# A change to a kernel

A Trainium2 kernel in Tile for eight cores. Each change is traced through the code before it is run; then its result is given, and at the end why.

## The inputs

From the reference program:

~~~python
D_MODEL = 2048
BATCH = 1
SEQ = 256
DEPTH = 1
HEAD_DIM = 64
N_HEADS_TOTAL = D_MODEL // HEAD_DIM
MIX_WIDTH = N_HEADS_TOTAL * HEAD_DIM
N_NSA_HEADS = N_HEADS_TOTAL // 2
N_FOX_HEADS = N_HEADS_TOTAL - N_NSA_HEADS
NSA_GQA = 4
N_NSA_KV = N_NSA_HEADS // NSA_GQA
CMP_BLOCK = 32
CMP_STRIDE = 16
CMP_HIDDEN = 2 * HEAD_DIM
SLC_BLOCK = 64
SLC_TOP_N = 16
WINDOW = 512
Q_BLOCK = 128
SLC_Q_BLOCK = 64
REL_BUCKETS = 32
REL_MAX_DIST = 128
N_GROUPS = 4
EXPERTS_PER_GROUP = 8
N_EXPERTS = N_GROUPS * EXPERTS_PER_GROUP
EXPERT_TOP_K = 2
EXPERT_FF = D_MODEL // 4
NORM_EPS = 1e-6
NEG_INF = -1e30
FORCE_BONUS = 1e4
NSA_Q_COLS = N_NSA_HEADS * HEAD_DIM
NSA_KV_COLS = N_NSA_KV * HEAD_DIM
NSA_GATE_COLS = N_NSA_HEADS * 3
FOX_COLS = N_FOX_HEADS * HEAD_DIM
IN_SPLIT_SIZES = (NSA_Q_COLS,) + (NSA_KV_COLS,) * 6 + (NSA_GATE_COLS, FOX_COLS, FOX_COLS, FOX_COLS, N_FOX_HEADS)
IN_COLS = sum(IN_SPLIT_SIZES)
kernel_name = 'hybrid_nsa_fox_hmoe'
~~~

The reference program's inputs, by name, type and shape, before any split over the cores:

~~~text
x: bfloat16 [1, 256, 2048]
attn_norm_w: bfloat16 [1, 2048]
w_in: bfloat16 [1, 2048, 5696]
cmp_pe_k: bfloat16 [1, 32, 64]
cmp_pe_v: bfloat16 [1, 32, 64]
cmp_k_w1: bfloat16 [1, 2048, 128]
cmp_k_w2: bfloat16 [1, 128, 64]
cmp_v_w1: bfloat16 [1, 2048, 128]
cmp_v_w2: bfloat16 [1, 128, 64]
rel_bias_table: bfloat16 [32, 16]
fox_forget_b: bfloat16 [1, 16]
nsa_out_norm_w: bfloat16 [1, 1024]
fox_out_norm_w: bfloat16 [1, 1024]
w_out: bfloat16 [1, 2048, 2048]
ffn_norm_w: bfloat16 [1, 2048]
router_group_w: bfloat16 [1, 2048, 4]
router_group_b: bfloat16 [1, 4]
router_expert_w: bfloat16 [1, 2048, 32]
router_expert_b: bfloat16 [1, 32]
expert_w_gate: bfloat16 [1, 32, 2048, 512]
expert_w_up: bfloat16 [1, 32, 2048, 512]
expert_w_down: bfloat16 [1, 32, 512, 2048]
final_norm_w: bfloat16 [2048]
~~~

## The kernel

This version passes the check below. Parts that the changes do not touch are left out, as marked.

~~~python
import ml_dtypes
import numpy as np
import concourse.bass as bass
from concourse import mybir
AF = mybir.ActivationFunctionType
ALU = mybir.AluOpType
AX = mybir.AxisListType
f32 = mybir.dt.float32
bf = mybir.dt.bfloat16
f16 = mybir.dt.float16
u16 = mybir.dt.uint16
u32 = mybir.dt.uint32
CORES = ("core_a", "core_b", "hbm")
GROUPS = [list(range(8))]
# ... lines 15 to 17 left out
CAP = 64
# ... lines 19 to 27 left out
def bucket_onehot():
    t = np.zeros((33, 512), np.float32)
    for k in range(512):
        d = 255 - k
        b = 32 if d < 0 else max(i for i, s in enumerate(BUCKET_START) if d >= s)
        t[b, k] = 1.0
    return t.astype(ml_dtypes.bfloat16)
def kernel(tc, ins, outs, dump=None):
    nc = tc.nc
    pid = nc.partition_id()
    role = pid % 2
    grp = pid // 2
    V, A, P, T, SP = nc.vector, nc.scalar, nc.gpsimd, nc.tensor, nc.sync
    win = ins["w_in"][0].rearrange("(k p) n -> p k n", p=128)
    xin = ins["x"][0].rearrange("(b p) d -> p b d", p=128)
    KB = 1024
    SLOT = 16 * KB
    LATE = 4 * SLOT
    sync_dep = mybir.DependencyInfo(mybir.DependencyClass.Sync, mybir.DependencyReason.DATA)
    order_dep = mybir.DependencyInfo(mybir.DependencyClass.NoSync, mybir.DependencyReason.DATA)
    class Paced:
        def __init__(self, depth, after=()):
# ... lines 50 to 62 stand in the diff
        return ins[name][0, e].rearrange("(k p) n -> p k n", p=128)
    with tc.sbuf_pool(name="big", bufs=1) as big, tc.sbuf_pool(name="keep", bufs=1) as kp, \
            tc.sbuf_pool(name="work", bufs=2) as wk, tc.psum_pool(name="ps", bufs=2) as ps:
        def bank(tag, bufs, dtype=f32, cols=None):
            cols = cols or (512 if dtype == f32 else 1024)
            return ps.tile([128, cols], dtype, tag=tag, bufs=bufs, name=tag)
# ... lines 69 to 71 left out
        P.affine_select(out=idf[:], in_=ones[:], pattern=[[1, 128]], compare_op=ALU.is_equal, fill=0.0, base=0, channel_multiplier=-1)
        idb = kp.tile([128, 128], bf, name="idb")
        V.tensor_copy(idb[:], idf[:])
        tab = kp.tile([33, 16], bf, name="tab")
        V.memset(tab[32:33, :], NEG)
        A.dma_start(out=tab[0:32, :], in_=ins["rel_bias_table"][:, :])
# ... lines 78 to 80 left out
        P.dma_start(out=pe[:, 0, :], in_=ins["cmp_pe_k"][0].rearrange("(k l) d -> k (l d)", l=2))
        P.dma_start(out=pe[:, 1, :], in_=ins["cmp_pe_v"][0].rearrange("(k l) d -> k (l d)", l=2))
        w2k = kp.tile([128, 2, 64], bf, name="w2k")
        w2v = kp.tile([128, 64], bf, name="w2v")
        for i in range(2):
            P.dma_start(out=w2k[:, i, :], in_=ins["cmp_k_w2"][0])
        P.dma_start(out=w2v[:], in_=ins["cmp_v_w2"][0])
# ... lines 88 to 95 stand in the diff
        tab4 = kp.tile([33, 4], bf, name="tab4")
        V.tensor_copy(tab4[:], tab[:, bass.ds(grp * 4, 4)])
        fps = bank("m", 2)
# ... lines 99 to 101 left out
        scr = nc.dram_tensor("bias_rows", [4, 512], bf)
        P.dma_start(out=scr[:, :], in_=frow[:])
        vps = bank("m", 2, bf)
        T.transpose(vps[:, 0:32], vrow[:], idb[0:32, 0:32])
# ... lines 106 to 116 stand in the diff
                k = k4 * 4 + kk
                for b in range(2):
                    T.transpose(tp[:, kk * 256 + b * 128: kk * 256 + b * 128 + 128], xb[:, b, k * 128:(k + 1) * 128], idb[:])
            for kk in range(4):
                k = k4 * 4 + kk
                if k4 < 1 or kk % 2 == 0:
                    V.tensor_scalar(out=xT[:, k, :], in0=tp[:, kk * 256:(kk + 1) * 256], scalar1=vT[:, k:k + 1], scalar2=None, op0=ALU.mult)
                else:
                    A.activation(out=xT[:, k, :], in_=tp[:, kk * 256:(kk + 1) * 256], func=AF.Copy, scale=vT[:, k:k + 1])
# ... lines 126 to 128 left out
        P.memset(nhalf[:], -0.5)
        def rsqrt_mean(out, ss, n, w):
            V.tensor_scalar(out=out, in0=ss, scalar1=1.0 / n, scalar2=EPS, op0=ALU.mult, op1=ALU.add)
            parts = out.shape[0]
            P.tensor_tensor(out=out, in0=out, in1=nhalf[0:parts, 0:w], op=ALU.pow)
# ... lines 134 to 140 stand in the diff
            T.matmul(rps[:, b * 128:(b + 1) * 128], ones[:], diag[:, b, :], start=True, stop=True)
        rbc = kp.tile([128, 256], f32, name="rbc")
        V.tensor_copy(rbc[:], rps[:, 0:256])
        rbcb = kp.tile([128, 256], bf, name="rbcb")
        V.memset(rbcb[:], 0.0)
        rbq = kp.tile([128, 256], f32, name="rbq")
# ... lines 147 to 157 stand in the diff
                v = wview(nme, e)
                stream += [(t[:, 2 * i:2 * i + 2, :], v[:, 2 * i:2 * i + 2, :]) for i in range(8)]
        wdv = ins["expert_w_down"][0].rearrange("e (c p) n -> p (e c) n", p=128)
        c0 = 0
        for w in wdp:
            cw = w.shape[2]
            for c in range(0, 16, 1024 // cw):
                stream.append((w[:, c:c + 1024 // cw, :], wdv[:, c:c + 1024 // cw, c0:c0 + cw]))
            c0 += cw
        EARLY = 32
        def proj_T(pst, lhs):
            for k in range(16):
                T.matmul(pst[:, 0:256], lhs(k), xT[:, k, :], start=k == 0, stop=k == 15)
# ... lines 171 to 178 stand in the diff
                paced(o, i)
# ... lines 180 to 186 stand in the diff
            V.tensor_reduce(out=nm[:, 1:2], in_=S[:, 0:256], axis=AX.X, op=ALU.max, negate=True)
            V.tensor_reduce(out=nm[:, 0:1], in_=S[:, 256:384], axis=AX.X, op=ALU.max, negate=True)
            A.activation(out=pr[:, 0:256], in_=S[:, 0:256], func=AF.Exp, bias=nm[:, 1:2], accum_out=su[:, 1:2])
            A.activation(out=pr[:, 256:384], in_=S[:, 256:384], func=AF.Exp, bias=nm[:, 0:1], accum_out=su[:, 0:1])
        def scaled_transpose(pr, gs, i, on_dve):
            dg = wk.tile([128, 2, 128], f16, name="dg", bufs=4)
            for b in range(2):
                V.tensor_scalar(out=dg[:, b, :], in0=idh[:], scalar1=gs[:, b:b + 1], scalar2=None, op0=ALU.mult)
            pt = bank("pt", 2)
# ... lines 196 to 202 stand in the diff
                A.copy(pts[:], pt[:, 0:384])
            return pts
        def pv_T(O, j, hh, v0, v1, pts, start, stop):
            rows = slice(64 * hh, 64 * hh + 64)
# ... lines 207 to 213 stand in the diff
            for b in range(2):
                T.matmul(sps[:, b:b + 1], sq[:, b * 128:(b + 1) * 128], ones[:, 0:1], start=True, stop=True)
            V.tensor_copy(pay[:, 256:260].bitcast(f32), sps[:, 0:2])
        def warm(n, after=None):
            wp = bank("m", 2)
            for i in range(n):
                m = T.matmul(wp[:, 0:256], idb[:], rbcb[:], start=True, stop=True)
                if after is not None and i == 0:
                    tc.add_manual_dep(m.ins, after.ins.name, sync_dep, reason="warm up")
# ... lines 223 to 228 stand in the diff
            V.tensor_tensor(out=kkT[0:64, :], in0=pst[0:64, 0:256], in1=rbc[0:64, :], op=ALU.mult)
            V.memset(kkT[64:128, 255:256], 0.0)
            V.tensor_tensor(out=kkT[64:128, 0:255], in0=pst[64:128, 1:256], in1=rbc[64:128, 1:256], op=ALU.mult)
            peps = bank("m", 2, bf)
            T.transpose(peps[:, 0:16], pe[:, i, :], idb[0:16, 0:16])
            peT = wk.tile([128, 16], bf, name=f"peT{i}", bufs=1)
            V.tensor_copy(peT[:], peps[:, 0:16])
            yield
            hps = bank("m", 2)
            kv = kkT[:].rearrange("p (c s) -> p c s", s=16)
            for kk in range(16):
                c0, s0 = (0, 2 * kk) if kk < 8 else (1, 2 * kk - 16)
                T.matmul(hps[:, 0:15], w1[:, kk, :], kv[:, c0:c0 + 15, s0], start=kk == 0, stop=False)
                T.matmul(hps[:, 0:15], w1[:, kk, :], peT[:, kk:kk + 1].to_broadcast([128, 15]), start=False, stop=kk == 15)
            hs = wk.tile([128, 15], f32, name=f"hs{i}", bufs=1)
            A.activation(out=hs[:], in_=hps[:, 0:15], func=AF.Exp, scale=-1.0)
            V.tensor_scalar(out=hs[:], in0=hs[:], scalar1=1.0, scalar2=None, op0=ALU.add)
            V.reciprocal(hs[:], hs[:])
            hid = wk.tile([128, 15], f16, name=f"hid{i}", bufs=1)
# ... lines 248 to 253 stand in the diff
        nwf = kp.tile([128, 2], f32, name="nwf")
        with tc.If(role < 1) as cond:
# ... lines 256 to 282 stand in the diff
            V.memset(bc[:], NEG)
            val = wk.tile([128, 1], f32, name="val", bufs=1)
            P.affine_select(out=val[:], in_=ones[:, 0:1], pattern=[[0, 1]], compare_op=ALU.is_ge, fill=0.0, base=-31, channel_multiplier=1)
            kcz = wk.tile([128, 2, 15], f16, name="kcz", bufs=1)
            V.memset(kcz[:], 0.0)
            pc = wk.tile([128, 8, 16], f16, name="pc", bufs=1)
            V.memset(pc[:], 0.0)
            V.tensor_copy(nwf[:], nw[:])
            ksw = [wk.tile([128, 256], f16, name=f"ksw{i}", bufs=1) for i in range(2)]
            for i in range(2):
# ... lines 293 to 304 stand in the diff
                j, hh = h // 2, h % 2
                rows = slice(64 * hh, 64 * hh + 64)
                kT = ksw[(hh + br) % 2]
                S = bank("s", 3)
                T.matmul(S[:, 0:256], anti[:], TT[:, h, :], start=True, stop=False)
                T.matmul(S[:, 256:384], anti[:], TT[:, h, 128:256], start=False, stop=False)
                T.matmul(S[:, 0:256], qT[rows, j, 128:256], kT[rows, 0:256], start=False, stop=False)
                T.matmul(S[:, 256:384], qT[rows, j, 0:128], kT[rows, 0:128], start=False, stop=True)
                exp_rows(S, prs[:, i, :], su[:, i, :])
            gl = wk.tile([128, 2, 12], f32, name="gl", bufs=1)
            for b in range(2):
                pst = bank("pt", 2)
                proj_tok(pst, wG, 12, b)
                V.tensor_scalar(out=gl[:, b, :], in0=pst[:, 0:12], scalar1=rstd[:, b:b + 1], scalar2=None, op0=ALU.mult)
            ig = wk.tile([128, 2, 12], f32, name="ig", bufs=1)
# ... lines 320 to 322 left out
            gs = wk.tile([128, 4, 2, 2], f32, name="gs", bufs=1)
            def norms(h):
# ... lines 325 to 327 left out
                V.reciprocal(g, g)
            pts = [None] * 8
            def turn(i):
                pts[i] = scaled_transpose(prs[:, i, :], gs[:, i // 2, i % 2, :], i, i % 4 == 3)
            comp = compress_hidden(wkc, w1k, 0)
            scores(0)
            scores(1)
            next(comp)
            norms(0)
            scores(2)
            hid = next(comp)
# ... lines 339 to 341 left out
            cps = bank("m", 2)
            T.matmul(cps[:, 0:15], w2k[:].rearrange("p a b -> p (a b)"), hid[:], start=True, stop=True)
            for hh in range(2):
                V.tensor_copy(kcz[64 * hh:64 * hh + 64, hh, :], cps[64 * hh:64 * hh + 64, 0:15])
            turn(1)
            scores(4)
            scp = bank("m", 2)
            scv = scp[:, 0:256].rearrange("p (hh j b c) -> p hh j b c", hh=2, b=2, c=32)[:, :, :, :, 0:16]
            for hh in range(2):
                for j in range(2):
                    h = 2 * j + hh
                    sl = scv[:, hh, j]
                    T.matmul(sl[:, 1, 0:14], anti[:], TT[:, h, 31:31 + 16 * 14].rearrange("p (c s) -> p c s", s=16)[:, :, 0], start=True, stop=False)
                    T.matmul(sl[:, 1, 14:15], anti[:], TT[:, h, 255:256], start=False, stop=False)
                    T.matmul(sl[:, 1, 0:15], qT[:, j, 128:256], kcz[:, hh, :], start=False, stop=True)
                    T.matmul(sl[:, 0, 0:6], anti[:], TT[:, h, 159:159 + 16 * 6].rearrange("p (c s) -> p c s", s=16)[:, :, 0], start=True, stop=False)
                    T.matmul(sl[:, 0, 6:7], anti[:], TT[:, h, 255:256], start=False, stop=False)
                    T.matmul(sl[:, 0, 7:15], idb[:], bc[:], start=False, stop=False)
                    T.matmul(sl[:, 0, 0:15], qT[:, j, 0:128], kcz[:, hh, :], start=False, stop=True)
# ... lines 361 to 364 left out
            sc = wk.tile([128, 8, 15], f32, name="sc", bufs=1)
            mc = wk.tile([128, 8], f32, name="mc", bufs=1)
            V.tensor_reduce(out=mc[:], in_=scx, axis=AX.X, op=ALU.max)
            V.tensor_tensor(out=sc[:], in0=scx, in1=mc[:].unsqueeze(2).to_broadcast([128, 8, 15]), op=ALU.subtract)
# ... lines 369 to 375 stand in the diff
                V.tensor_scalar(out=vv[:, b, :], in0=pst[:, 0:128], scalar1=rstd[:, b:b + 1], scalar2=None, op0=ALU.mult)
            load_more(ld)
            V.tensor_reduce(out=mc[:], in_=sc[:], axis=AX.X, op=ALU.add)
            mcv = mc[:].rearrange("p (hh j b) -> p hh j b", hh=2, b=2)
            ic = ig[:].rearrange("p b (j hh r) -> p hh j b r", hh=2, r=3)
            V.tensor_scalar(out=mc[:], in0=mc[:], scalar1=1e-30, scalar2=None, op0=ALU.max)
            for hh in range(2):
                V.tensor_tensor(out=mcv[:, hh], in0=mcv[:, hh], in1=ic[:, hh, :, :, 0], op=ALU.mult)
            V.reciprocal(mc[:], mc[:])
# ... lines 385 to 390 left out
            pcp = bank("m", 2, f16)
# ... lines 392 to 398 left out
            for h in (0, 1):
                for br in range(2):
                    pv_T(O, h // 2, h % 2, vv[:, 0, 64 * br:64 * br + 64], vv[:, 1, 64 * br:64 * br + 64], pts[2 * h + br], br == 0 and h < 2, False)
            for h in (2, 3):
                for br in range(2):
                    pv_T(O, h // 2, h % 2, vv[:, 0, 64 * br:64 * br + 64], vv[:, 1, 64 * br:64 * br + 64], pts[2 * h + br], br == 0 and h < 2, False)
        with cond.Else():
            nw2 = wk.tile([128, 2], bf, name="nw2", bufs=1)
            SP.dma_start(out=nw2[:], in_=ins["fox_out_norm_w"][0, bass.ds(grp * 256, 256)].rearrange("(j p) -> p j", p=128))
# ... lines 408 to 453 stand in the diff
            A.activation(out=az[:], in_=az[:], func=AF.Ln, bias=1.0)
            V.tensor_scalar(out=z[:], in0=z[:], scalar1=-1.0, scalar2=0.0, op0=ALU.mult, op1=ALU.max)
            V.tensor_tensor(out=z[:], in0=z[:], in1=az[:], op=ALU.add)
# ... lines 457 to 500 stand in the diff
        P.iota(iof[:], pattern=[[1, 32]], base=0, channel_multiplier=0, allow_small_or_imprecise_dtypes=True)
        iog = kp.tile([128, 32], f32, name="iog")
        P.iota(iog[:], pattern=[[1, 4], [0, 8]], base=0, channel_multiplier=0, allow_small_or_imprecise_dtypes=True)
        iol = kp.tile([128, 4], f32, name="iol")
        V.tensor_copy(iol[:], iof[:, bass.ds(pid * 4, 4)])
        us = kp.tile([128, 128], f32, name="us")
        P.affine_select(out=us[:], in_=ones[:], pattern=[[1, 128]], compare_op=ALU.is_gt, fill=0.0, base=0, channel_multiplier=-1)
# ... lines 508 to 517 left out
        ei = kp.tile([128, 2, 8], u32, name="ei")
        eif = kp.tile([128, 2, 2], f32, name="eif")
        s16 = kp.tile([128, 16], f32, name="s16")
# ... lines 521 to 528 stand in the diff
            for b in range(2):
                P.tensor_copy(selr[:, j, b, 32 * j + 16 * b:32 * j + 16 * b + 16], s16[:])
                P.tensor_copy(selh[:, j, b, 32 * j + 16 * b:32 * j + 16 * b + 16], ids[:])
        blk = kp.tile([128, 128], f32, name="blk")
        V.tensor_reduce(out=blk[:, 0:32], in_=idf[:].rearrange("q (j t) -> q t j", t=32), axis=AX.X, op=ALU.add)
        for j in range(1, 4):
            V.tensor_copy(blk[:, 32 * j:32 * j + 32], blk[:, 0:32])
        rest = Paced(4, arm_last)
        rv = kp.tile([16, 8, 64], f16, name="rv")
# ... lines 538 to 549 stand in the diff
            with tc.collective(replica_groups=GROUPS, shared_outs=[d for d, _ in pairs], sems=len(pairs)) as cc:
# ... lines 551 to 558 stand in the diff
        P.dma_start(out=xsl[:], in_=xin[:, :, bass.ds(pid * 256, 256)])
        fns = kp.tile([128, 2], bf, name="fns")
        P.dma_start(out=fns[:], in_=ins["ffn_norm_w"][0, bass.ds(pid * 256, 256)].rearrange("(j p) -> p j", p=128))
# ... lines 562 to 564 left out
        P.dma_start(out=wrb[:, :, 0:4], in_=ins["router_group_w"][0].rearrange("(c p) n -> p c n", p=128))
        P.dma_start(out=wrb[:, :, 4:36], in_=ins["router_expert_w"][0].rearrange("(c p) n -> p c n", p=128))
        wrf = kp.tile([128, 2, 36], f32, name="wrf")
        V.tensor_copy(wrf[:], wrb[:])
        rbias = kp.tile([128, 36], bf, name="rbias")
        P.dma_start(out=rbias[:, 0:4], in_=ins["router_group_b"][:, :].to_broadcast([128, 4]))
        P.dma_start(out=rbias[:, 4:36], in_=ins["router_expert_b"][:, :].to_broadcast([128, 32]))
        for o, i in stream[EARLY + 8:]:
            rest(o, i)
        st = kp.tile([128, 2, 2], f32, name="st")
        sta = kp.tile([128, 2, 2], f32, name="sta")
        for t, r in ((sta, r1a), (st, r1b)):
            V.tensor_reduce(out=t[:], in_=r[:, :, 256:260].bitcast(f32).rearrange("p (g r) b -> p r b g", r=2), axis=AX.X, op=ALU.add)
        V.tensor_tensor(out=st[:], in0=st[:], in1=sta[:], op=ALU.add)
# ... lines 579 to 585 left out
        hps2 = [bank("s", 3) for b in range(2)]
        for j, r1 in ((0, r1a), (1, r1b)):
            for b in range(2):
                for r in range(2):
                    for n, R in enumerate(range(r, 8, 2)):
                        ch = (R + j) if r == 0 else (R + 7 + j)
                        T.matmul(hps2[b][:, r * 256:(r + 1) * 256], r1[:, R, b * 128:b * 128 + 128], wout[:, ch, :],
                                 start=j == 0 and r == 0 and n == 0, stop=j == 1 and r == 1 and n == 3)
        for b in range(2):
# ... lines 595 to 597 left out
            htp = bank("pt", 2)
            for c in range(2):
                T.transpose(htp[:, c * 128:(c + 1) * 128], hsl[:, b, c * 128:(c + 1) * 128], idf[:])
            jk = wk.tile([128, 256], bf, name="jk")
# ... lines 602 to 604 left out
            lps = bank("m", 2)
            for c in range(2):
                T.matmul(lps[:, 0:36], hwT[:, c, b * 128:(b + 1) * 128], wrf[:, c, :], start=c == 0, stop=c == 1)
            V.tensor_copy(plog[:, b, 0:36], lps[:, 0:36])
        V.tensor_copy(pay2[:], hsl[:].rearrange("p b c -> p (b c)"))
        rl = kp.tile([128, 8, 80], f32, name="rl")
        r2 = kp.tile([128, 8, 512], bf, name="r2")
        share([(rl[:], plog[:].rearrange("p b f -> p (b f)")), (r2[:], pay2[:])])
        tot = kp.tile([128, 2, 40], f32, name="tot")
        tsum = V.tensor_reduce(out=tot[:].rearrange("p b f -> p (b f)"), in_=rl[:].rearrange("p r f -> p f r"), axis=AX.X, op=ALU.add)
# ... lines 615 to 630 left out
        V.tensor_tensor(out=EM[:], in0=EM[:], in1=EL[:], op=ALU.add)
# ... lines 632 to 641 left out
        pps = bank("m", 2)
# ... lines 643 to 646 left out
        V.tensor_scalar(out=sel1[:], in0=sel[:], scalar1=-1000.0, scalar2=1000.0, op0=ALU.mult, op1=ALU.add)
        V.tensor_tensor(out=pos[:], in0=pps[:, 0:8].rearrange("p (b e) -> p b e", b=2), in1=sel1[:], op=ALU.add)
        G = kp.tile([128, 2, 4, CAP], bf, name="G")
        Gr = kp.tile([128, 2, 4, CAP], f16, name="Gr")
# ... lines 651 to 655 left out
        for k2 in range(8):
            gp = bank("s", 3)
            for i in range(2):
                for b in range(2):
                    xg_last = T.matmul(gp[:, i * 256:(i + 1) * 256], r2[:, k2, b * 256 + i * 128: b * 256 + i * 128 + 128], Gr[:, b, :, :].rearrange("p e s -> p (e s)"), start=b == 0, stop=b == 1)
# ... lines 661 to 667 left out
        V.tensor_tensor(out=ge[:], in0=LG[:, :, 0:4], in1=g8[:, :, 0:1].to_broadcast([128, 2, 4]), op=ALU.subtract)
        A.activation(out=ge[:], in_=ge[:], func=AF.Exp)
        pg = kp.tile([128, 2], f32, name="pg")
        V.tensor_reduce(out=pg[:], in_=ge[:], axis=AX.X, op=ALU.add)
        wt = kp.tile([128, 2, 2], f32, name="wt")
        V.tensor_tensor(out=wt[:, :, 1], in0=e8[:, :, 1], in1=e8[:, :, 0], op=ALU.subtract)
        A.activation(out=wt[:, :, 1], in_=wt[:, :, 1], func=AF.Exp)
        V.scalar_tensor_tensor(out=wt[:, :, 0], in0=wt[:, :, 1], scalar=1.0, in1=pg[:], op0=ALU.add, op1=ALU.mult)
        V.reciprocal(wt[:, :, 0], wt[:, :, 0])
        V.tensor_tensor(out=wt[:, :, 1], in0=wt[:, :, 1], in1=wt[:, :, 0], op=ALU.mult)
# ... lines 678 to 681 left out
        V.tensor_tensor(out=cwl[:], in0=cwl[:], in1=sel1[:], op=ALU.add)
        for b in range(2):
            P.tensor_tensor(out=Gc[:, b, :, :], in0=G[:, b, :, :], in1=cwl[:, b, :].unsqueeze(2).to_broadcast([128, 4, CAP]), op=ALU.mult)
        GT = kp.tile([128, 2, 256], bf, name="GT")
        gtp = bank("m", 2, bf)
        for pr in range(2):
            for b in range(2):
                t = T.transpose(gtp[:, pr * 256 + b * 128: pr * 256 + b * 128 + 128], Gc[:, b, 2 * pr:2 * pr + 2, :].rearrange("p e s -> p (e s)"), idb[:])
                tc.add_manual_dep(t.ins, xg_last.ins.name, order_dep, reason="gather first")
        V.tensor_copy(GT[:].rearrange("p a t -> p (a t)"), gtp[:, 0:512])
        he = kp.tile([128, 4, 4, CAP], bf, name="he")
        for e in range(4):
            gu = bank("s", 3)
            for half, w in enumerate((wg[e], wu[e])):
# ... lines 696 to 699 left out
            sg = wk.tile([128, 4 * CAP], f32, name="sg")
            A.activation(out=sg[:], in_=gu[:, 0:4 * CAP], func=AF.Silu)
            V.tensor_tensor(out=he[:, e, :, :].rearrange("p f s -> p (f s)"), in0=sg[:], in1=gu[:, 4 * CAP:8 * CAP], op=ALU.mult)
        send = big.tile([128, 2, 2048], bf, name="send", offset=3 * SLOT)
        fwb = big.tile([128, 512], bf, name="fwb", offset=3 * SLOT + 8 * KB)
        for j in range(4):
# ... lines 706 to 719 stand in the diff
                    yp = bank("pt", 2)
# ... lines 721 to 727 stand in the diff
                sl = slice(j * 512 + c0, j * 512 + c0 + cw)
                for b in range(2):
                    op = bank("m", 2)
                    for pr in range(2):
                        T.matmul(op[:, 0:cw], GT[:, pr, b * 128:(b + 1) * 128], ysb[pr][:, 0:cw], start=pr == 0, stop=pr == 1)
                    if b == 0:
# ... lines 734 to 747 stand in the diff
        for i in range(2):
            c = slice(256 * i, 256 * i + 256)
            A.activation(out=jk2[:], in_=zp[:, c], func=AF.Square, accum_out=zss[:, i:i + 1])
            V.tensor_tensor(out=zw[:, c], in0=zp[:, c], in1=fwb[:, c], op=ALU.mult)
        zsp = bank("m", 2)
# ... lines 753 to 756 left out
        V.reciprocal(zr[:], zr[:])
        fin = big.tile([128, 512], bf, name="fin", offset=5 * SLOT + 2 * KB)
        V.tensor_scalar(out=fin[:], in0=zw[:], scalar1=zr[:], scalar2=None, op0=ALU.mult)
        allo = big.tile([128, 8, 512], bf, name="allo", offset=5 * SLOT + 4 * KB)
# ... lines 761 to 765 left out
~~~

## The check

Each version is built for the chip and then run in the instruction-level simulator with its race detector on. The run must end, and the outputs must be finite and agree with the reference within bounds. A version can fail by a data race, a semaphore race, a deadlock, NaN or inf, wrong values, a read of memory that it has not written, or a refusal by the build. The simulator fills memory that was never written with NaN and refuses most reads of bytes that still belong to an earlier tile. Tile gives a tile its slot at its first write; tiles of one tag take their slots in the order in which the code first writes them, while other ready work may be reordered; a deadlock over slots is found when the kernel is built.

## Change 1, to the kernel above

~~~diff
--- before.py
+++ after.py
@@ -50,13 +50,11 @@
             self.depth, self.sent, self.after = depth, [], after
         def __call__(self, out, in_):
             d = SP.dma_start(out=out, in_=in_)
-            for a in self.after:
-                tc.add_manual_dep(d.ins, a.ins.name, sync_dep, reason="bulk load order")
-            self.after = ()
-            if self.sent:
-                tc.add_manual_dep(d.ins, self.sent[-1].ins.name, order_dep, reason="bulk load order")
-            if len(self.sent) >= self.depth:
-                tc.add_manual_dep(d.ins, self.sent[-self.depth].ins.name, sync_dep, reason="bulk load pacing")
+            n = len(self.sent)
+            for a in ([self.sent[-1]] if n else [p.sent[-1] for p in self.after]):
+                tc.add_manual_dep(d.ins, a.ins.name, order_dep, reason="bulk load order")
+            for a in ([self.sent[-self.depth]] if n >= self.depth else [p.sent[n - self.depth] for p in self.after]):
+                tc.add_manual_dep(d.ins, a.ins.name, sync_dep, reason="bulk load pacing")
             self.sent.append(d)
             return d
     def wview(name, e):
@@ -88,8 +86,18 @@
         vrow = kp.tile([32, 128], bf, name="vrow")
         A.dma_start(out=vrow[0:16, :], in_=ins["attn_norm_w"][0].rearrange("(r c) -> r c", c=128))
         A.dma_start(out=vrow[16:32, :], in_=ins["ffn_norm_w"][0].rearrange("(r c) -> r c", c=128))
-        slot4 = big.tile([128, 8192], bf, name="slot4", offset=LATE)
-        xb = slot4[:, 0:4096].rearrange("p (b d) -> p b d", b=2)
+        arena = big.tile([128, 5 * SLOT // 2], bf, name="arena", offset=LATE)
+        def late(shape, dtype, off):
+            n = int(np.prod(shape[1:])) * mybir.dt.size(dtype) // 2
+            v = arena[0:shape[0], off // 2:off // 2 + n]
+            if dtype != bf:
+                v = v.bitcast(dtype)
+            if len(shape) == 3:
+                v = v.rearrange("p (a b) -> p a b", a=shape[1])
+            elif len(shape) == 4:
+                v = v.rearrange("p (a b c) -> p a b c", a=shape[1], b=shape[2])
+            return v
+        xb = late([128, 2, 2048], bf, 0)
         for hf in range(2):
             for b in range(2):
                 SP.dma_start(out=xb[:, b, hf * 1024:(hf + 1) * 1024], in_=xin[:, b, hf * 1024:(hf + 1) * 1024])
@@ -106,11 +114,11 @@
         vT = kp.tile([128, 32], f32, name="vT")
         V.tensor_copy(vT[:], vps[:, 0:32])
         ss = kp.tile([128, 2, 2], f32, name="ss")
-        junk = big.tile([128, 1024], bf, name="junk", offset=LATE + 16 * KB)
+        junk = late([128, 1024], bf, 16 * KB)
         for hf in range(2):
             for b in range(2):
                 A.activation(out=junk[:], in_=xb[:, b, hf * 1024:(hf + 1) * 1024], func=AF.Square, accum_out=ss[:, b, hf:hf + 1])
-        xT = slot4[:, 4096:8192].bitcast(f16).rearrange("p (k t) -> p k t", k=16)
+        xT = late([128, 16, 256], f16, 8 * KB)
         for k4 in range(4):
             tp = bank("s", 3, bf)
             for kk in range(4):
@@ -134,7 +142,7 @@
         rstd = kp.tile([128, 2], f32, name="rstd")
         V.tensor_reduce(out=rstd[:], in_=ss[:], axis=AX.X, op=ALU.add)
         rsqrt_mean(rstd[:], rstd[:], 2048, 2)
-        diag = big.tile([128, 2, 128], f32, name="diag", offset=LATE + 20 * KB)
+        diag = late([128, 2, 128], f32, 20 * KB)
         rps = bank("m", 2)
         for b in range(2):
             V.tensor_scalar(out=diag[:, b, :], in0=idf[:], scalar1=rstd[:, b:b + 1], scalar2=None, op0=ALU.mult)
@@ -147,11 +155,12 @@
         V.tensor_scalar(out=rbq[:], in0=rbc[:], scalar1=0.125, scalar2=None, op0=ALU.mult)
         pay1a = kp.tile([128, 260], f16, name="pay1a")
         pay1b = kp.tile([128, 260], f16, name="pay1b")
-        wout = big.tile([128, 16, 256], bf, name="wout", offset=LATE + 63 * KB)
-        wg = [slot4[:].rearrange("p (k n) -> p k n", k=16) if e == 2 else big.tile([128, 16, 512], bf, name=f"wg{e}", offset=(2 * e) * SLOT) for e in range(4)]
-        wu = [big.tile([128, 16, 512], bf, name=f"wu{e}", offset=(2 * e + 1) * SLOT) for e in range(4)]
-        wdp = [big.tile([128, 16, w], bf, name=f"wd{n}", offset=o) for n, (w, o) in enumerate(
-            ((512, 8 * SLOT), (512, 0), (512, SLOT), (256, 2 * SLOT), (256, 2 * SLOT + 8 * KB)))]
+        wout = late([128, 16, 256], bf, 63 * KB)
+        def slot(i):
+            return late([128, 16, 512], bf, (i - 4) * SLOT) if i >= 4 else big.tile([128, 16, 512], bf, name=f"slot{i}", offset=i * SLOT)
+        wg, wu = zip(*[(slot(2 * e), slot(2 * e + 1)) for e in range(4)])
+        wdp = [late([128, 16, 512], bf, 4 * SLOT)] + [big.tile([128, 16, w], bf, name=f"wd{n}", offset=o) for n, w, o in (
+            (1, 512, 0), (2, 512, SLOT), (3, 256, 2 * SLOT), (4, 256, 2 * SLOT + 8 * KB))]
         stream = []
         for e in range(4):
             for t, nme in ((wg[e], "expert_w_gate"), (wu[e], "expert_w_up")):
@@ -171,8 +180,6 @@
         def proj_tok(pst, w, n, b):
             for k in range(16):
                 T.matmul(pst[:, 0:n], xT[:, k, b * 128:(b + 1) * 128], w[:, k, 0:n], start=k == 0, stop=k == 15)
-        def late(shape, dtype, name, off):
-            return big.tile(shape, dtype, name=name, offset=LATE + off)
         def load_rest(paced):
             paced(wout[:], ins["w_out"][0].rearrange("(k p) n -> p k n", p=128))
             for o, i in stream[:EARLY]:
@@ -180,7 +187,7 @@
         def load_more(paced):
             for o, i in stream[EARLY:EARLY + 8]:
                 paced(o, i)
-            arm_last.append(paced.sent[-1])
+            arm_last.append(paced)
         arm_last = []
         def exp_rows(S, pr, su):
             nm = wk.tile([128, 2], f32, name="nm", bufs=4)
@@ -196,7 +203,7 @@
             T.matmul(pt[:, 0:128], pr[:, 256:384], dg[:, 0, :], start=True, stop=True)
             T.matmul(pt[:, 128:256], pr[:, 0:128], dg[:, 1, :], start=True, stop=True)
             T.matmul(pt[:, 256:384], pr[:, 128:256], dg[:, 1, :], start=True, stop=True)
-            pts = late([128, 384], f16, f"pts{i}", 40 * KB + 768 * i)
+            pts = late([128, 384], f16, 40 * KB + 768 * i)
             if on_dve:
                 V.tensor_copy(pts[:], pt[:, 0:384])
             else:
@@ -207,7 +214,7 @@
             T.matmul(O[rows, j * 256:(j + 1) * 256], v0, pts[:, 0:256], start=start, stop=False)
             T.matmul(O[rows, j * 256 + 128:(j + 1) * 256], v1, pts[:, 256:384], start=False, stop=stop)
         def finish_heads(O, nw, j):
-            pay, sq = (pay1a, pay1b)[j], late([128, 256], f32, f"sqT{j}", (20 + j) * KB)
+            pay, sq = (pay1a, pay1b)[j], late([128, 256], f32, (20 + j) * KB)
             A.activation(out=sq[:], in_=O[:, j * 256:(j + 1) * 256], func=AF.Square)
             V.tensor_scalar(out=pay[:, 0:256], in0=O[:, j * 256:(j + 1) * 256], scalar1=nw[:, j:j + 1], scalar2=None, op0=ALU.mult)
             sps = bank("m", 2)
@@ -223,6 +230,7 @@
         idh = kp.tile([128, 128], f16, name="idh")
         V.tensor_copy(idh[:], idf[:])
         def compress_hidden(w, w1, i):
+            V.tensor_copy(w[:, :, 64:128], w[:, :, 0:64])
             pst = bank("pt", 2)
             proj_T(pst, lambda k: w[:, k, :])
             kkT = wk.tile([128, 256], f16, name=f"kkT{i}", bufs=1)
@@ -248,6 +256,12 @@
             V.tensor_tensor(out=hid[:], in0=hs[:], in1=hps[:, 0:15], op=ALU.mult)
             yield hid
         O = bank("o", 1)
+        UU = late([128, 384], bf, 57344)
+        MM = late([128, 256], bf, 61184)
+        qT2 = late([128, 2, 256], f16, 59136)
+        kT2 = late([128, 2, 256], f16, 60160)
+        vf = late([128, 2, 256], f16, 58112)
+        nlb = late([128, 16, 128], bf, 51200)
         payv = kp.tile([16, 64], f16, name="payv")
         V.memset(payv[:], 0.0)
         pcT = kp.tile([16, 4, 256], f16, name="pcT")
@@ -256,27 +270,26 @@
             nw = wk.tile([128, 2], bf, name="nw", bufs=1)
             SP.dma_start(out=nw[:], in_=ins["nsa_out_norm_w"][0, bass.ds(grp * 256, 256)].rearrange("(j p) -> p j", p=128), )
             ld = Paced(4)
-            wkc = late([128, 16, 128], bf, "wkc", 24 * KB)
-            w1k = late([128, 16, 128], bf, "w1k", 32 * KB)
-            wq = late([128, 16, 256], bf, "wq", 40 * KB)
-            wC = late([128, 16, 192], bf, "wC", 48 * KB)
-            wD = late([128, 16, 128], bf, "wD", 54 * KB)
-            wG = late([128, 16, 12], bf, "wG", 28 * KB)
-            TT = late([128, 4, 256], bf, "TT", 60 * KB)
+            wkc = late([128, 16, 128], bf, 24 * KB)
+            w1k = late([128, 16, 128], bf, 32 * KB)
+            wq = late([128, 16, 256], bf, 40 * KB)
+            wC = late([128, 16, 192], bf, 48 * KB)
+            wD = late([128, 16, 128], bf, 54 * KB)
+            wG = late([128, 16, 12], bf, 28 * KB)
+            TT = late([128, 4, 256], bf, 60 * KB)
             ld(wC[:, :, 0:64], win[:, :, bass.ds(grp * 64 + 1536, 64)])
             ld(wC[:, :, 64:128], win[:, :, bass.ds(grp * 64 + 2048, 64)])
             ld(wq[:], win[:, :, bass.ds(grp * 256, 256)])
-            ld(TT[:], bass.AP(scr, 0, [[1, 128], [512, 4], [1, 256]]))
             ld(wG[:], win[:, :, bass.ds(grp * 12 + 2560, 12)])
             ld(wkc[:, :, 0:64], win[:, :, bass.ds(grp * 64 + 1024, 64)])
+            ld(TT[:], bass.AP(scr, 0, [[1, 128], [512, 4], [1, 256]]))
             ld(w1k[:], ins["cmp_k_w1"][0].rearrange("(k p) n -> p k n", p=128))
             ld(wD[:, :, 0:64], win[:, :, bass.ds(grp * 64 + 1792, 64)])
             ld(wD[:, :, 64:128], win[:, :, bass.ds(grp * 64 + 2304, 64)])
             load_rest(ld)
             V.tensor_copy(wC[:, :, 128:192], wC[:, :, 0:64])
-            V.tensor_copy(wkc[:, :, 64:128], wkc[:, :, 0:64])
             anti = wk.tile([128, 128], bf, name="anti", bufs=1)
-            af = late([128, 128], f32, "af", 24064)
+            af = late([128, 128], f32, 24064)
             P.affine_select(out=af[:], in_=ones[:], pattern=[[1, 128]], compare_op=ALU.is_equal, fill=0.0, base=-127, channel_multiplier=1)
             V.tensor_copy(anti[:], af[:])
             bc = wk.tile([128, 8], bf, name="bc", bufs=1)
@@ -293,12 +306,12 @@
                 pst = bank("s", 3)
                 proj_T(pst, lambda k: wC[:, k, 64 * i:64 * i + 128])
                 V.tensor_tensor(out=ksw[i][:], in0=pst[:, 0:256], in1=rbc[:], op=ALU.mult)
-            qT = late([128, 2, 256], f16, "qT", 21504)
+            qT = late([128, 2, 256], f16, 21504)
             for j in range(2):
                 pst = bank("s", 3)
                 proj_T(pst, lambda k: wq[:, k, 128 * j:128 * j + 128])
                 V.tensor_tensor(out=qT[:, j, :], in0=pst[:, 0:256], in1=rbq[:], op=ALU.mult)
-            prs = late([128, 8, 384], f16, "prs", 48 * KB)
+            prs = late([128, 8, 384], f16, 48 * KB)
             su = wk.tile([128, 8, 2], f32, name="su", bufs=1)
             def scores(i):
                 h, br = i // 2, i % 2
@@ -369,7 +382,7 @@
             A.activation(out=sc[:], in_=sc[:], func=AF.Exp)
             turn(3)
             scores(6)
-            vv = late([128, 2, 128], f16, "vv", 22528)
+            vv = late([128, 2, 128], f16, 22528)
             for b in range(2):
                 pst = bank("pt", 2)
                 proj_tok(pst, wD, 128, b)
@@ -408,46 +421,41 @@
             fbb = wk.tile([128, 4], bf, name="fbb", bufs=1)
             SP.dma_start(out=fbb[:], in_=ins["fox_forget_b"][:, bass.ds(grp * 4, 4)].to_broadcast([128, 4]))
             ld = Paced(4)
-            wq2 = late([128, 16, 256], bf, "wq2", 24 * KB)
-            wk2 = late([128, 16, 256], bf, "wk2", 32 * KB)
-            wv2 = late([128, 16, 260], bf, "wv2", 40 * KB)
-            wvc = late([128, 16, 128], bf, "wvc", 16 * KB)
-            w1v = late([128, 16, 128], bf, "w1v", 20 * KB)
+            wq2 = late([128, 16, 256], bf, 24 * KB)
+            wk2 = late([128, 16, 256], bf, 32 * KB)
+            wv2 = late([128, 16, 260], bf, 40 * KB)
+            wvc = late([128, 16, 128], bf, 16 * KB)
+            w1v = late([128, 16, 128], bf, 20 * KB)
             ld(wq2[:], win[:, :, bass.ds(grp * 256 + 2608, 256)])
             ld(wk2[:], win[:, :, bass.ds(grp * 256 + 3632, 256)])
             ld(wv2[:, :, 256:260], win[:, :, bass.ds(grp * 4 + 5680, 4)])
             ld(wv2[:, :, 0:256], win[:, :, bass.ds(grp * 256 + 4656, 256)])
             ld(wvc[:, :, 0:64], win[:, :, bass.ds(grp * 64 + 1280, 64)])
             ld(w1v[:], ins["cmp_v_w1"][0].rearrange("(k p) n -> p k n", p=128))
-            V.tensor_copy(wvc[:, :, 64:128], wvc[:, :, 0:64])
             load_rest(ld)
             V.tensor_copy(nwf[:], nw2[:])
-            uf = late([128, 128], f32, "uf", 62208)
+            uf = late([128, 128], f32, 62208)
             P.affine_select(out=uf[:], in_=ones[:], pattern=[[1, 128]], compare_op=ALU.is_ge, fill=0.0, base=0, channel_multiplier=-1)
-            UU = late([128, 384], bf, "UU", 57344)
             V.memset(UU[:], 1.0)
             V.tensor_copy(UU[:, 0:128], uf[:])
             V.tensor_copy(UU[:, 256:384], uf[:])
-            zf = late([128, 128], f32, "zf", 61696)
+            zf = late([128, 128], f32, 61696)
             V.memset(zf[:], 0.0)
             P.affine_select(out=zf[:], in_=zf[:], pattern=[[-1, 128]], compare_op=ALU.is_ge, fill=NEG, base=0, channel_multiplier=1)
-            MM = late([128, 256], bf, "MM", 61184)
             V.tensor_copy(MM[:, 0:128], zf[:])
             V.tensor_copy(MM[:, 128:256], zf[:])
-            qT2 = late([128, 2, 256], f16, "qT2", 59136)
-            kT2 = late([128, 2, 256], f16, "kT2", 60160)
             for dst, w, r in ((qT2, wq2, rbq), (kT2, wk2, rbc)):
                 for j in range(2):
                     pst = bank("s", 3)
                     proj_T(pst, lambda k: w[:, k, 128 * j:128 * j + 128])
                     V.tensor_tensor(out=dst[:, j, :], in0=pst[:, 0:256], in1=r[:], op=ALU.mult)
-            vf = late([128, 2, 256], f16, "vf", 58112)
             z = wk.tile([128, 2, 4], f32, name="z", bufs=1)
             for b in range(2):
                 pst = bank("s", 3)
                 proj_tok(pst, wv2, 260, b)
                 V.tensor_scalar(out=vf[:, b, :], in0=pst[:, 0:256], scalar1=rstd[:, b:b + 1], scalar2=None, op0=ALU.mult)
                 V.scalar_tensor_tensor(out=z[:, b, :], in0=pst[:, 256:260], scalar=rstd[:, b:b + 1], in1=fbb[:], op0=ALU.mult, op1=ALU.add)
+            comp = compress_hidden(wvc, w1v, 1)
             az = wk.tile([128, 2, 4], f32, name="az", bufs=1)
             V.scalar_tensor_tensor(out=az[:], in0=z[:], scalar=-1.0, in1=z[:], op0=ALU.mult, op1=ALU.max)
             A.activation(out=az[:], in_=az[:], func=AF.Exp, scale=-1.0)
@@ -457,44 +465,13 @@
             nl = wk.tile([128, 2, 2, 4], bf, name="nl", bufs=1)
             V.tensor_copy(nl[:, 0, :, :], z[:])
             V.tensor_tensor(out=nl[:, 1, :, :], in0=z[:], in1=nl[:, 0, :, :], op=ALU.subtract)
-            nlb = late([128, 16, 128], bf, "nlb", 51200)
             V.tensor_copy(nlb[:], nl[:].rearrange("p i b h -> p (i b h)").unsqueeze(2).to_broadcast([128, 16, 128]))
-            prs2 = late([128, 4, 384], f16, "prs2", 24 * KB)
-            su2 = wk.tile([128, 4, 2], f32, name="su2", bufs=1)
-            gs2 = wk.tile([128, 4, 2], f32, name="gs2", bufs=1)
-            O2 = O
-            def scores2(h):
-                j, hh = h // 2, h % 2
-                rows = slice(64 * hh, 64 * hh + 64)
-                S = bank("s", 3)
-                T.matmul(S[:, 0:384], nlb[:, h, :], UU[:], start=True, stop=False)
-                T.matmul(S[:, 0:384], nlb[:, 8 + h, :], UU[:], start=False, stop=False)
-                T.matmul(S[:, 128:256], nlb[:, 4 + h, :], UU[:, 0:128], start=False, stop=False)
-                T.matmul(S[:, 128:256], nlb[:, 12 + h, :], UU[:, 0:128], start=False, stop=False)
-                T.matmul(S[:, 128:384], idb[:], MM[:], start=False, stop=False)
-                T.matmul(S[:, 0:256], qT2[rows, j, 128:256], kT2[rows, j, 0:256], start=False, stop=False)
-                T.matmul(S[:, 256:384], qT2[rows, j, 0:128], kT2[rows, j, 0:128], start=False, stop=True)
-                exp_rows(S, prs2[:, h, :], su2[:, h, :])
-                V.tensor_scalar(out=gs2[:, h, :], in0=su2[:, h, :], scalar1=1e-30, scalar2=None, op0=ALU.max)
-                V.reciprocal(gs2[:, h, :], gs2[:, h, :])
-            def attend2(h):
-                pts = scaled_transpose(prs2[:, h, :], gs2[:, h, :], h, h % 2 == 1)
-                pv_T(O2, h // 2, h % 2, vf[:, 0, h * 64:(h + 1) * 64], vf[:, 1, h * 64:(h + 1) * 64], pts, True, True)
-            comp = compress_hidden(wvc, w1v, 1)
-            scores2(0)
-            scores2(1)
             next(comp)
             load_more(ld)
-            scores2(2)
-            attend2(0)
             hid = next(comp)
-            scores2(3)
-            attend2(1)
             cps = bank("m", 2)
             T.matmul(cps[0:15, 0:64], hid[:], w2v[:], start=True, stop=True)
             V.tensor_copy(payv[0:15, :], cps[0:15, 0:64])
-            attend2(2)
-            attend2(3)
         io = kp.tile([128, CAP], f32, name="io")
         P.iota(io[:], pattern=[[1, CAP]], base=0, channel_multiplier=0, allow_small_or_imprecise_dtypes=True)
         iof = kp.tile([128, 32], f32, name="iof")
@@ -521,8 +498,12 @@
         V.tensor_reduce(out=s16[:], in_=idf[:].rearrange("q (r p) -> q p r", p=16), axis=AX.X, op=ALU.add)
         selr = kp.tile([128, 4, 2, 128], bf, name="selr")
         selh = kp.tile([128, 4, 2, 128], bf, name="selh")
-        P.memset(selr[:], 0.0)
-        P.memset(selh[:], 0.0)
+        d = P.memset(selr[:], 0.0)
+        for p in arm_last:
+            tc.add_manual_dep(d.ins, p.sent[-1].ins.name, sync_dep, reason="off the arms' way")
+        d = P.memset(selh[:], 0.0)
+        for p in arm_last:
+            tc.add_manual_dep(d.ins, p.sent[-1].ins.name, sync_dep, reason="off the arms' way")
         ids = kp.tile([128, 16], bf, name="ids")
         V.tensor_copy(ids[:], idb[:, bass.ds(pid * 16, 16)])
         for j in range(4):
@@ -538,12 +519,40 @@
         with tc.collective(replica_groups=GROUPS, shared_outs=[rv[:]], sems=1) as cc:
             inc = cc.remote_dma_broadcast_einops(rv[:], payv[:], remote_sem=cc.sems[0], repeat="R p f -> S p R f")
             cc.wait_inc(cc.sems[0], inc, acquire=[rv[:]])
-        with tc.If(role < 1):
+        with tc.If(role < 1) as cond:
             vc = wk.tile([16, 64], f16, name="vc", bufs=1)
             V.tensor_copy(vc[:], rv[:, bass.ds(grp * 2 + 1, 1), :].rearrange("p o d -> p (o d)"))
             for h in range(4):
                 j, hh = h // 2, h % 2
                 T.matmul(O[64 * hh:64 * hh + 64, j * 256:(j + 1) * 256], vc[:], pcT[:, h, :], start=False, stop=j == 1)
+        with cond.Else():
+            prs2 = late([128, 4, 384], f16, 24 * KB)
+            su2 = wk.tile([128, 4, 2], f32, name="su2", bufs=1)
+            gs2 = wk.tile([128, 4, 2], f32, name="gs2", bufs=1)
+            O2 = O
+            def scores2(h):
+                j, hh = h // 2, h % 2
+                rows = slice(64 * hh, 64 * hh + 64)
+                S = bank("s", 3)
+                T.matmul(S[:, 0:384], nlb[:, h, :], UU[:], start=True, stop=False)
+                T.matmul(S[:, 0:384], nlb[:, 8 + h, :], UU[:], start=False, stop=False)
+                T.matmul(S[:, 128:256], nlb[:, 4 + h, :], UU[:, 0:128], start=False, stop=False)
+                T.matmul(S[:, 128:256], nlb[:, 12 + h, :], UU[:, 0:128], start=False, stop=False)
+                T.matmul(S[:, 128:384], idb[:], MM[:], start=False, stop=False)
+                T.matmul(S[:, 0:256], qT2[rows, j, 128:256], kT2[rows, j, 0:256], start=False, stop=False)
+                T.matmul(S[:, 256:384], qT2[rows, j, 0:128], kT2[rows, j, 0:128], start=False, stop=True)
+                exp_rows(S, prs2[:, h, :], su2[:, h, :])
+                V.tensor_scalar(out=gs2[:, h, :], in0=su2[:, h, :], scalar1=1e-30, scalar2=None, op0=ALU.max)
+                V.reciprocal(gs2[:, h, :], gs2[:, h, :])
+            def attend2(h):
+                pts = scaled_transpose(prs2[:, h, :], gs2[:, h, :], h, h % 2 == 1)
+                pv_T(O2, h // 2, h % 2, vf[:, 0, h * 64:(h + 1) * 64], vf[:, 1, h * 64:(h + 1) * 64], pts, True, True)
+            scores2(0)
+            scores2(1)
+            for h in range(4):
+                if h < 2:
+                    scores2(h + 2)
+                attend2(h)
         for j in range(2):
             finish_heads(O, nwf, j)
         def share(pairs, **kw):
@@ -551,8 +560,8 @@
                 incs = [cc.remote_dma_broadcast_einops(d, x, remote_sem=q, repeat="R p f -> S p R f") for (d, x), q in zip(pairs, cc.sems)]
                 for (d, _), q, inc in zip(pairs, cc.sems, incs):
                     cc.wait_inc(q, inc, acquire=[d])
-        r1a = late([128, 8, 260], f16, "r1a", 71 * KB)
-        r1b = late([128, 8, 260], f16, "r1b", 71 * KB + 4160)
+        r1a = late([128, 8, 260], f16, 71 * KB)
+        r1b = late([128, 8, 260], f16, 71 * KB + 4160)
         share([(r1a[:].bitcast(u16), pay1a[:].bitcast(u16)), (r1b[:].bitcast(u16), pay1b[:].bitcast(u16))])
         warm(8)
         xsl = kp.tile([128, 2, 256], bf, name="xsl")
@@ -706,14 +715,10 @@
             P.dma_start(out=fwb[32 * j:32 * j + 32, :], in_=ins["final_norm_w"][j * 512:(j + 1) * 512].unsqueeze(0).to_broadcast([32, 512]))
         pieces = [(0, 0, 512), (1, 0, 512), (2, 0, 512), (3, 0, 256), (3, 256, 256)]
         zp = bank("o", 1)
-        r3 = [big.tile([128, 2, cw], bf, name=f"r3_{n}", offset=4 * SLOT + n * 2 * KB) for n, (j, c0, cw) in enumerate(pieces)]
-        with tc.collective(replica_groups=GROUPS, shared_outs=[r[:] for r in r3], sems=len(pieces)) as cc:
+        parts = [(0, 4, 0, 1792), (4, 5, 1792, 256)]
+        r3 = [big.tile([128, 2, w], bf, name=f"r3_{n}", offset=4 * SLOT + n * 8 * KB) for n, (_, _, _, w) in enumerate(parts)]
+        with tc.collective(replica_groups=GROUPS, shared_outs=[r[:] for r in r3], sems=2) as cc:
             incs = []
-            def arrive(n):
-                j, c0, cw = pieces[n]
-                cc.wait_inc(cc.sems[n], incs[n], acquire=[r3[n][:]])
-                for b in range(2):
-                    T.matmul(zp[:, c0:c0 + cw], selr[:, j, b, :], r3[n][:, b, :], start=False, stop=n == len(pieces) - 1 and b == 1)
             for n, (j, c0, cw) in enumerate(pieces):
                 ysb = []
                 for pr in range(2):
@@ -721,7 +726,7 @@
                     for ee in range(2):
                         e = 2 * pr + ee
                         for f in range(4):
-                            T.matmul(yp[64 * ee:64 * ee + 64, 0:cw], he[:, e, f, :], wdp[n][:, e * 4 + f, :], start=f == 0, stop=f == 3)
+                            last = T.matmul(yp[64 * ee:64 * ee + 64, 0:cw], he[:, e, f, :], wdp[n][:, e * 4 + f, :], start=f == 0, stop=f == 3)
                     y1 = wk.tile([128, 512], bf, name="y1", bufs=3)
                     A.copy(y1[:, 0:cw], yp[:, 0:cw])
                     ysb.append(y1)
@@ -734,14 +739,20 @@
                         V.tensor_copy(send[:, b, sl], op[:, 0:cw])
                     else:
                         A.copy(send[:, b, sl], op[:, 0:cw])
-                incs.append(cc.remote_dma_broadcast_einops(r3[n][:], send[:, :, sl], remote_sem=cc.sems[n], rearrange="R (S p) b f -> S (R p) b f"))
                 if n == 0:
                     for k in range(8):
                         for b in range(2):
-                            T.matmul(zp[:, (k % 2) * 256:(k % 2) * 256 + 256], selh[:, k // 2, b, :], r2[:, k, b * 256:(b + 1) * 256], start=k == 0 and b == 0, stop=False)
-                else:
-                    arrive(n - 1)
-            arrive(len(pieces) - 1)
+                            t = T.matmul(zp[:, (k % 2) * 256:(k % 2) * 256 + 256], selh[:, k // 2, b, :], r2[:, k, b * 256:(b + 1) * 256], start=k == 0 and b == 0, stop=False)
+                            tc.add_manual_dep(t.ins, last.ins.name, order_dep, reason="off the gather's way")
+                for q, (_, p1, first, w) in enumerate(parts):
+                    if n == p1 - 1:
+                        incs.append(cc.remote_dma_broadcast_einops(r3[q][:], send[:, :, first:first + w], remote_sem=cc.sems[q], rearrange="R (S p) b f -> S (R p) b f"))
+            for q, (p0, p1, first, w) in enumerate(parts):
+                cc.wait_inc(cc.sems[q], incs[q], acquire=[r3[q][:]])
+                for j, c0, cw in pieces[p0:p1]:
+                    o = j * 512 + c0 - first
+                    for b in range(2):
+                        T.matmul(zp[:, c0:c0 + cw], selr[:, j, b, :], r3[q][:, b, o:o + cw], start=False, stop=q == 1 and b == 1)
         zss = kp.tile([128, 2], f32, name="zss")
         jk2 = wk.tile([128, 256], bf, name="jk2", bufs=1)
         zw = big.tile([128, 512], f32, name="zw", offset=5 * SLOT)
~~~

### Trace

1. Hunks in order.
 - `Paced`: a successor's first four loads pace against the predecessors' last four.
 - `arena`, 5*SLOT = 81920 B per partition at LATE, replaces `slot4` and every separate late tile; `late` now returns views of it. `xb`, `junk`, `xT`, `diag` become views.
 - `wout`, `wg`, `wu`, `wdp`: slots 4 to 8 become views, slots 0 to 3 remain tiles.
 - `load_more` appends the `Paced` object itself. `pts`, `sq` and the arm buffers lose their names.
 - `compress_hidden` gains the 64-column copy.
 - `UU`, `MM`, `qT2`, `kT2`, `vf`, `nlb` are named before the If.
 - NSA arm: the `TT` load moves. Fox arm: attention moves to the Else of the second If.
 - `selr` and `selh` memsets get sync deps.
 - `r1a` and `r1b` become views.
 - Tail: five exchanges become two, `r3` is two tiles, `selh` matmuls get an order dep, arrivals move to the end.

2. `Paced`. For `ld`, `after` is `()`: n=0 gives two empty lists, n=1 orders on `sent[-1]`, n=4 syncs on `sent[-4]`, the first load. For `rest`, `after` is the list `arm_last`, which holds both arms' objects when `rest` is built. n=0: order on each `sent[-1]`, sync on `sent[-4]`; n=3: sync on `sent[-1]`; n=4: its own first. Each arm sent far more than four loads, so the indices exist. The edges only pace; data hazards are tracked from the accesses themselves.

3. `late` arithmetic. `[128,2,2048]` bf gives n=4096, columns 0 to 4096. `xT` f16 at 8 KiB: columns 4096 to 8192, bitcast, then viewed as 16x256. `af` f32 at 24064: column 12032, n=256, bitcast to 128 floats; 24064 divides by 4. The largest end is `r1b`: 72704+4160+4160 = 81024, below 81920. `wdp[0]` ends at 65536+16384 = 81920 exactly. No access leaves the arena.

4. Do views still work where tiles stood? `w.shape[2]` is taken from the `wdp[0]` view; `rsqrt_mean` already reads `.shape` from an access pattern. `t[:, 2*i:2*i+2, :]` and `wout[:, ch, :]` are slices of a 3-D pattern, as `xT` already was. Slicing again with `[:]` is harmless.

5. Overlaps inside the arena are now ordered by read/write history instead of tile release. `wg[2]` (0 to 16 KiB) lands on `xb` and `xT`; its loads, `stream[32:40]`, are issued by `load_more`, after the last `proj_T` or `proj_tok` in each arm's code. In the fox arm `next(comp)` holds that projection and precedes `load_more(ld)`. These are write-after-read pairs traced in the right order. `wdp[0]` (64 to 80 KiB) covers most of `wout` (63 to 71) and `r1a`/`r1b` (71 up). Its loads come from `stream[EARLY + 8:]`, traced by `rest(o, i)` BEFORE the `hps2` matmuls that read `wout` and `r1a`. Does that load overwrite `wout` before it is read?

6. Count the stream: 64 entries for gates and ups, then `wdp[0]`. The `rest` loop as printed runs to the end of the stream, and it precedes both `V.tensor_reduce(... in_=r[:, :, 256:260] ...)` and `T.matmul(hps2[b]..., r1[:, R, ...], wout[:, ch, :])`. With the old code, `wdp[0]` was a distinct tile at 8*SLOT: its first write had to wait for the release of `wout`, `r1a` and `r1b`, and a release depends on all accessors, those later in the code included. That release wait kept the load behind the reads although it was traced earlier.

7. In the new code all four are views of one tile, so no release stands between them. Hazards go by program order: the `wdp[0]` DMA writes bytes 65536 to 81920 after `wout`'s load and the r1 arrival (write after write). The later `hps2` matmuls then read `wout` and `r1a` bytes as read-after-write on the `wdp[0]` DMA. The tracked order is therefore load, then read, the opposite of what is needed.

8. Real bytes: `wout` is 64512 to 72704, and only its first 1024 B per partition (rows ch 0 and 1, 512 B each) escape; ch 2 to 15 lie in 65536 to 72704 and are overwritten. `r1a` at 72704 to 76864 and `r1b` at 76864 to 81024 are wholly inside. `wdp[0]` chunks are `1024 // 512 = 2` rows, eight loads, covering all 16 KiB. So `hps2` would multiply down-projection weights by down-projection weights, and `st` would sum weight bits bitcast to f32.

9. Is any printed line between able to close this? The `rest` loop's edges are `order_dep` and `sync_dep` among bulk loads only. No manual dep ties a `wdp[0]` load to `hps2`. Lines 579 to 585 and 595 to 597 are left out, but they stand after the loop, and a reader traced there sees already overwritten bytes. The tracked dependencies make the outcome regular: the reads wait for the load, so no race is reported.

10. The same pattern elsewhere? `wu[2]`, `wg[3]`, `wu[3]` cover 16 to 64 KiB, over `prs2`, `pts`, `sq`, `nlb`; all those reads are traced before the `rest` loop, in the two Ifs and `finish_heads`. `wg[3]`/`wu[3]` end at 65536 and the latter takes 49152 to 65536, so it also covers `wout`'s remaining 1024 B (64512 to 65536). Thus every `wout` row is lost.

11. Remaining places. The copy inside `compress_hidden` runs at the first `next`, after the load and before `proj_T`. `UU`, `MM`, `qT2`, `kT2`, `vf`, `nlb` are written in the fox arm and read in the later Else on the same cores; nothing traced between writes 51200 to 61696. The memset deps are local. In the tail `o` runs 0, 512, 1024, 1536 and then 0, inside widths 1792 and 256. `r3` waits for the arena's release, which needs the n=0 `wdp[0]` matmuls; these need nothing from `r3`, so no cycle shows.

12. Could the garbage be NaN or inf first? Weight pairs read as f32 statistics are finite for ordinary bf16 weights, but a sum of such values may be negative, and the following power of -0.5 (the `rsqrt_mean` form; its use on `st` is in a left-out line) would give NaN. Two 16-bit weights make an f32 of weight-like size and either sign. Eps 1e-6 would not rescue a negative mean, unless the division makes it tiny: even by 2048, weights near 0.04, eight addends, give about 0.1/2048 = 5e-5, above 1e-6. Across 128 partitions and two columns negative sums are nearly sure.

13. Forecast: the certain fault is the overwrite of `wout`, `r1a` and `r1b` by loads traced before their readers, on every schedule. It raises no race. A negative mean square under the power -0.5 makes NaN the likelier first sign, with finite wrong values next.

Verdict before the run: it produces NaN or inf (chance of passing: 10 in 100).

### Result

The version produced NaN or inf.

~~~text
concourse.bass_interp.WorkerFailure: Worker process crashed during simulation: 1 (exit code 1), 2 (exit code 1), 3 (exit code 1), 4 (exit code 1), 5 (exit code 1), 6 (exit code 1), 7 (exit code 1), 8 (exit code 1)
Worker 1 raised bass_rust.NonfiniteError: st_1289 has 58 nan elements, 45.3125%
(The other workers' errors are in this exception's `raised`, and on stderr.)
~~~

## Trying a fix

Steps 6 to 10 found this: the `rest` loop's `wdp[0]` loads overwrite `r1a` and `r1b` before `st` is reduced from them. `st_1289` with 58 NaN among 128 elements fits step 12. Loads from `stream[63]` on must follow the `hps2` reads.

~~~diff
--- before.py
+++ after.py
@@ -579,5 +579,5 @@
         P.dma_start(out=rbias[:, 0:4], in_=ins["router_group_b"][:, :].to_broadcast([128, 4]))
         P.dma_start(out=rbias[:, 4:36], in_=ins["router_expert_b"][:, :].to_broadcast([128, 32]))
-        for o, i in stream[EARLY + 8:]:
+        for o, i in stream[EARLY + 8:EARLY + 31]:
             rest(o, i)
         st = kp.tile([128, 2, 2], f32, name="st")
@@ -601,4 +601,6 @@
                         T.matmul(hps2[b][:, r * 256:(r + 1) * 256], r1[:, R, b * 128:b * 128 + 128], wout[:, ch, :],
                                  start=j == 0 and r == 0 and n == 0, stop=j == 1 and r == 1 and n == 3)
+        for pair in stream[EARLY + 31:]:
+            rest(*pair)
         for b in range(2):
             hp = hps2[b]
~~~

`stream[62]` ends at byte 63488, below `wout` at 64512. `stream[63]` and all of `wdp` now come after the `st` and `hps2` reads, so these writes wait for them. Stream order and pacing stay, and no space is added. The risk left is the tail: `r3` waits for the whole arena, whose last readers stand inside the collective. That wait shows no cycle, but the first failure hid its run. Chance of passing: 82 in 100.

The patched version passed the check.

The run confirms the patch: the loads that reuse `wout`, `r1a` and `r1b` now follow their reads, and the two-part tail ends without a deadlock. It cures the fault in the simulator; the patched version was not run on a chip. All of change 1 stays. The `wdp[1]` to `wdp[4]` loads move too, although they overlap none of these buffers. In either place they first wait for the last use of the gate and up tiles on their bytes, and those uses come later in the code. The power behind `st` rests on left-out lines.

## Why change 1 failed

Rule, from Tile's dependency tracking: two accesses to the same bytes of one tile, at least one of them a write, are ordered as the code writes them. Before the change these buffers were separate tiles placed by offset in `big`, and a first write into a later tile waited for the last use of the earlier ones on its bytes, uses later in the code included.

A chip would be harmed too: the generated waits enforce the same order (not run).

The trace in hindsight. The forecast was right, and by the true cause. Steps 5 to 8 decided it, step 10 added the `wu[3]` overlap that explains why the repair cuts at entry 63, and step 12 gave the likely path to NaN. Step 3 is false where it calls `r1b` the largest end: its own next sentence puts the end of `wdp[0]` at 81920, past 81024, though no access leaves the arena all the same. Step 12 is false in a count, "Across 128 partitions and two columns": `st` is `[128, 2, 2]`, four values per partition. Its eight addends recount correctly, four in `r1a` and four in `r1b`. The power on `st` and the divisor 2048 rested on left-out lines and a guess. The result settles that `st` held NaN and that no race was reported first. The patched version keeps the lines of `r3` in step 11 and of `Paced` in step 2 and passed, so those lines raise no fault in the check.

To carry over. When separate tiles at overlapping offsets become views of one tile, check that every write into reused bytes stands in the code after the last read of the old contents, because the release that used to delay the write is gone.
